# A change to a kernel

A Trainium2 kernel in raw Bass. Each change is traced through the code before it is run; then its result is given, and at the end why.

## The inputs

From the reference program:

~~~python
D_MODEL = 1024
BATCH = 1
SEQ = 512
DEPTH = 1
DEC_BATCH = 1
DEC_SEQ = 256
PAST_LEN = 128
D_MIX = D_MODEL
ATTN_WIDTH = D_MIX // 2
POOL_WIDTH = D_MIX - ATTN_WIDTH
V_HEAD_DIM = 128
MLA_HEADS = ATTN_WIDTH // V_HEAD_DIM
QK_NOPE_DIM = 128
QK_ROPE_DIM = 64
QK_DIM = QK_NOPE_DIM + QK_ROPE_DIM
Q_LORA_RANK = 384
KV_LORA_RANK = 256
ROPE_THETA = 10000.0
Q_BLOCK = 128
POOL_WINDOWS = (2, 4, 8, 16)
N_POOL_GROUPS = len(POOL_WINDOWS)
POOL_CH = POOL_WIDTH // N_POOL_GROUPS
IN_WIDTH = Q_LORA_RANK + KV_LORA_RANK + QK_ROPE_DIM + POOL_WIDTH
N_GROUPS = 4
EXPERTS_PER_GROUP = 8
N_EXPERTS = N_GROUPS * EXPERTS_PER_GROUP
TOP_K = 2
EXPERT_HIDDEN = 256
EPS = 1e-6
kernel_name = "hymba_mla_pool_hmoe_encoder"
_drawn_inputs = setup_inputs
def setup_inputs(seed: int = 0) -> dict:
    key = jax.random.key(seed)
    ks = jax.random.split(key, 22)
    f32 = jnp.float32
    def nrm(k, shape, fan_in):
        return jax.random.normal(k, shape, f32) * (fan_in ** -0.5)
    def gain(k, shape):
        return 1.0 + 0.1 * jax.random.normal(k, shape, f32)
    return {
        "x_prompt": jax.random.normal(ks[0], (BATCH, SEQ, D_MODEL), f32),
        "x_sample": jax.random.normal(ks[1], (DEC_BATCH, DEC_SEQ, D_MODEL), f32),
        "g_attn_norm": gain(ks[2], (DEPTH, D_MODEL)),
        "w_in": nrm(ks[3], (DEPTH, D_MODEL, IN_WIDTH), D_MODEL),
        "g_q_lat": gain(ks[4], (DEPTH, Q_LORA_RANK)),
        "g_kv_lat": gain(ks[5], (DEPTH, KV_LORA_RANK)),
        "w_uq": nrm(ks[6], (DEPTH, Q_LORA_RANK, MLA_HEADS * QK_DIM), Q_LORA_RANK),
        "w_ukv": nrm(ks[7], (DEPTH, KV_LORA_RANK, MLA_HEADS * (QK_NOPE_DIM + V_HEAD_DIM)), KV_LORA_RANK),
        "g_q_head": gain(ks[8], (DEPTH, QK_DIM)),
        "g_k_head": gain(ks[9], (DEPTH, QK_DIM)),
        "w_pool": nrm(ks[10], (DEPTH, N_POOL_GROUPS, POOL_CH, POOL_CH), POOL_CH),
        "pool_scale": gain(ks[11], (DEPTH, POOL_WIDTH)),
        "w_out": nrm(ks[12], (DEPTH, D_MIX, D_MODEL), D_MIX),
        "g_ffn_norm": gain(ks[13], (DEPTH, D_MODEL)),
        "w_group_router": nrm(ks[14], (DEPTH, D_MODEL, N_GROUPS), D_MODEL),
        "b_group_router": 0.01 * jax.random.normal(ks[15], (DEPTH, N_GROUPS), f32),
        "w_expert_router": nrm(ks[16], (DEPTH, D_MODEL, N_EXPERTS), D_MODEL),
        "b_expert_router": 0.01 * jax.random.normal(ks[17], (DEPTH, N_EXPERTS), f32),
        "w_gate": nrm(ks[18], (DEPTH, N_EXPERTS, D_MODEL, EXPERT_HIDDEN), D_MODEL),
        "w_up": nrm(ks[19], (DEPTH, N_EXPERTS, D_MODEL, EXPERT_HIDDEN), D_MODEL),
        "w_down": nrm(ks[20], (DEPTH, N_EXPERTS, EXPERT_HIDDEN, D_MODEL), EXPERT_HIDDEN),
    }
def setup_inputs(seed=0):
    import zlib
    import numpy as np
    out = dict(_drawn_inputs(seed))
    spreads = {}
    factors = {'g_q_lat': 3.152,
     'g_q_head': 3.731,
     'g_k_head': 3.481,
     'b_group_router': 46.914,
     'b_expert_router': 4.928}
    for name, (base, spread) in spreads.items():
        noise = np.random.default_rng([zlib.crc32(name.encode()), seed]).standard_normal(out[name].shape)
        drawn = base * np.exp(spread * noise) if base else spread * noise
        out[name] = __import__('jax').numpy.asarray(drawn.astype(out[name].dtype))
    for name, factor in factors.items():
        out[name] = (out[name] * factor).astype(out[name].dtype)
    return out
~~~

## The kernel

This version passes the check below. Parts that the changes do not touch are left out, as marked.

~~~python
from contextlib import ExitStack
import numpy as np
import concourse.bass as bass
from concourse import mybir
from concourse.alu_op_type import AluOpType as ALU
F32 = mybir.dt.float32
F32R = mybir.dt.float32r
BF16 = mybir.dt.bfloat16
I32 = mybir.dt.int32
U32 = mybir.dt.uint32
ACT = mybir.ActivationFunctionType
AX = mybir.AxisListType
P = 128
D = 1024
KD = D // P
SEQS = (512, 256)
T = sum(SEQS)
NT = T // P
FIRST = (0, SEQS[0] // P)
TILES = tuple(s // P for s in SEQS)
H = 4
DN, DR, DV = 128, 64, 128
DQK = DN + DR
RQ, RKV = 384, 256
KQ, KKV = RQ // P, RKV // P
NU = 512
NG, GC = 4, 128
# ... lines 28 to 31 left out
EG, EPG = 4, 8
E = EG * EPG
FH = 256
LANE = 64
PAIRS = E // 2
PASSES = T // LANE
# ... lines 38 to 40 left out
SCALE = float(DQK) ** -0.5
BIG = 1e30
C_ID, C_LTRI, C_IOTA = 0, P, 2 * P
# ... lines 44 to 46 left out
def host_constants():
# ... lines 48 to 56 left out
    rope = np.concatenate([cos, sin, cos, sin], -1).astype(np.float32)
# ... lines 58 to 68 left out
        for kind in range(3):
# ... lines 70 to 73 left out
    tokens = (np.arange(P)[:, None] + P * np.arange(NT)[None, :]).astype(np.int32)
    slots = np.broadcast_to((T + np.arange(2 * LANE))[None, :, None], (PASSES, 2 * LANE, PAIRS))
    slots = np.ascontiguousarray(slots.reshape(-1, 1).astype(np.int32))
    zeros = np.zeros((P, D), np.float32)
# ... lines 78 to 84 stand in the diff
        def sem(name):
            return ctx.enter_context(nc.semaphore(name))
        def region(size, *groups):
            got = []
            for group in groups:
                with ExitStack() as one:
                    used = 0
                    for name, shape, dt in group:
                        got.append(one.enter_context(nc.sbuf_tensor(name, shape, dt)))
                        used += (int(np.prod(shape[1:])) * (2 if dt == BF16 else 4) + 31) // 32 * 32
                    assert used <= size, (group[0][0], used, size)
            hold = group[0][0] + "_region"
# ... lines 97 to 110 stand in the diff
            W_BYTES,
            [("expert_w1", [P, 2, 3, 2 * D], F32)],
# ... lines 113 to 115 left out
        (qT, kT, w_in_hi, o_hi, pool_hi, w_out_hi, pool_lo0, w2, xT, s_act, hid, hT) = region(
            2 * H * T * 4 + KD * IN_W * 4,
            [("qT", [P, H, T], F32), ("kT", [P, H, T], F32), ("w_in_hi", [P, KD, IN_W], F32R)],
            [("o_hi", [P, H, T], F32R), ("pool_hi", [P, NG, T], F32R), ("w_out_hi", [P, KD, D], F32R),
# ... lines 120 to 134 stand in the diff
            [("w_uq_hi", [P, KQ, H * DQK], F32R), ("w_ukv_sb", [P, KKV, H * (DN + DV)], F32),
             ("x_sb", [P, 2, D], F32), ("aT_hi", [P, KD, P], F32R),
# ... lines 137 to 154 left out
        V_ATTN, V_Q, V_KV, V_NOPE, V_POOL = 0, KD, KD + KQ, KD + KQ + KKV, KD + KQ + KKV + 2
        ps = ctx.enter_context(nc.psum_tensor("ps", [P, 8, 512], F32))
        ident = consts[:, C_ID:C_ID + P]
# ... lines 158 to 162 left out
        gains_in, setup_dram = sem("gains_in"), sem("setup_dram")
# ... lines 164 to 167 left out
        x_res_in, g_ffn_in = sem("x_res_in"), sem("g_ffn_in")
# ... lines 169 to 185 left out
        s_ready, row_max, neg_max, exp_done, recip_done, p_done, p_tr = (
            sem(n) for n in ("s_ready", "row_max", "neg_max", "exp_done", "recip_done", "p_done", "p_tr"))
# ... lines 188 to 194 stand in the diff
        wts_done, val_done, slot_a_done, slot_b_done, slot_mm = (
# ... lines 196 to 202 stand in the diff
                self.o = o
                self.gathered = [sem(f"{prefix}gathered{b}") for b in range(3 if o == 0 else 1)]
                self.x_tr, self.x_act, self.x_dve = sem(prefix + "x_tr"), sem(prefix + "x_act"), sem(prefix + "x_dve")
                self.gu_mm, self.silu_done = sem(prefix + "gu_mm"), sem(prefix + "silu_done")
                self.gate_done, self.hid_done = sem(prefix + "gate_done"), sem(prefix + "hid_done")
                self.h_tr, self.hT_done, self.y_mm = sem(prefix + "h_tr"), sem(prefix + "hT_done"), sem(prefix + "y_mm")
                self.y_act, self.y_dve, self.added = sem(prefix + "y_act"), sem(prefix + "y_dve"), sem(prefix + "added")
        main, over = PassSignals("main_", 0), PassSignals("more_", 1)
# ... lines 211 to 222 left out
        def load_pair(sp, j, b, parts=range(6)):
            for n in parts:
                what, lane = n // 2, n % 2
                if n >= 3:
                    sp.wait_ge(part_in[n - 3], 16 * (j + 1))
                elif not (isinstance(j, int) and j == 0):
                    sp.wait_ge(part_in[n + 3], 16 * j)
                name, k = ("w_gate", "w_up", "w_down")[what], 2 if what == 2 else KD
                src = a[name][0, bass.ds(PAIRS * lane + j, 1)].rearrange("e (p k) f -> p (e k f)", k=k)
                sp.dma_start(weights[b][:, lane, what, :], src).then_inc(part_in[n], 16)
# ... lines 233 to 261 left out
        def pT_copy(eng, m, u):
# ... lines 263 to 267 left out
            dst = pT[:, u, 0:TILES[s], qt * P:(qt + 1) * P]
            src = ps[:, 4 + u, 0:SEQS[s]].rearrange("p (c t) -> p c t", c=TILES[s])
# ... lines 270 to 276 left out
        def o_copy(eng, m, u):
            eng.wait_ge(pv_done, 2 * last_of_head.index(m) + u + 1)
            place, n, h = o_place(m)
            if u == 0:
                eng.activation(o_hi[:, h, place], ps[:, 6, 0:n], ACT.Copy).then_inc(o_act, 1)
            else:
                eng.tensor_copy(o_hi[:, h + 1, place], ps[:, 7, 0:n]).then_inc(o_dve, 1)
        def o_split(dve, m):
            g = last_of_head.index(m)
            place, n, h = o_place(m)
            for u, high_done in ((1, o_dve), (0, o_act)):
# ... lines 288 to 294 stand in the diff
            def load_x(i):
                sp.dma_start(x_sb[:, i % 2, :], x_dram(i)).then_inc(x_in[i % 2], 16)
            load_x(0)
            sp.dma_start(consts[:, :], a["consts"]).then_inc(consts_in, 16)
            for k in range(KD):
                sp.dma_start(w_in_raw[:, k, :], a["w_in"][0, k * P:(k + 1) * P, :]).then_inc(w_row_in[k], 16)
# ... lines 301 to 313 stand in the diff
                small += [(g_rope[:, 2 * n, :], g.partition_broadcast(P)),
                          (g_rope[:, 2 * n + 1, 0:half], g[:, half:DR].partition_broadcast(P)),
                          (g_rope[:, 2 * n + 1, half:DR], g[:, 0:half].partition_broadcast(P))]
            with nc.allow_non_contiguous_dma(reason="a few hundred short rows"):
# ... lines 318 to 326 stand in the diff
                load_x(i)
            sp.wait_ge(kv_mm, NT)
# ... lines 329 to 337 left out
            for k in range(KD):
                if k >= 3:
                    sp.wait_ge(w_out_lo_done, k - 2)
# ... lines 341 to 379 stand in the diff
            sp.reg_mov(more, 0)
            def refill(j, b):
                todo = sp.value_load(counts_i[0:1, 3, bass.ds(j - 3, 1)], min_val=0, max_val=PASSES - 1)
                sp.reg_add(more, more, todo)
                passes = sp.snap(more)
                def used(kind):
                    sp.wait_ge(kind(main), j - 2)
                    sp.wait_ge(kind(over), passes)
# ... lines 388 to 397 left out
        def _(pe):
            def x_transposes(i):
# ... lines 400 to 403 left out
                for k in range(KD):
                    mm = pe.transpose(ps[:, k // 4, (k % 4) * P:(k % 4 + 1) * P], x_sb[:, i % 2, k * P:(k + 1) * P], ident)
                    if k % 4 == 3:
                        mm.then_inc(x_tr, 1)
            def split_product(dst, ks, l_hi, l_lo, r_hi, r_lo, first=True, last=True, lo_ready=None):
# ... lines 409 to 413 left out
                for k in ks:
                    mm = pe.matmul(dst, l_lo(k), r_hi(k), start=False, stop=(last and k == ks[-1]))
# ... lines 416 to 605 left out
            def out_part(i, n, pool_part):
# ... lines 607 to 616 left out
                mm = split_product(dst, range(H, KD), lambda k: pool_hi[:, k - H, t],
# ... lines 618 to 620 left out
            def h_transposes(i, half):
# ... lines 622 to 624 left out
                for k in range(4):
                    c = half * 512 + k * P
                    mm = pe.transpose(ps[:, 4, k * P:(k + 1) * P], h_sb[:, i % 2, c:c + P], ident)
                mm.then_inc(a2_tr, 1)
            def logits(i, half):
# ... lines 630 to 635 left out
                for k in range(4 * half, 4 * half + 4):
                    mm = pe.matmul(ps[:, 7, 0:EG + E], a2T[:, k, :], w_router[:, k, :], start=(k == 0), stop=(k == KD - 1))
                if half == 1:
                    mm.then_inc(lg_mm, 1)
            def ranks(i):
                pe.wait_ge(mask_done, i + 1)
                if i >= 1:
                    pe.wait_ge(pos_done, i)
                pe.matmul(ps[:, 6, 0:E], ones_bf, m_sum[:, 0, :], start=True, stop=False)
# ... lines 645 to 653 stand in the diff
                out_part(i, 0, False)
# ... lines 655 to 672 left out
            slots(NT - 1)
            pe.wait_ge(pos_done, NT)
            pe.matmul(ps[:, 6, 128:128 + E], ones_bf, m_sum[:, 0, :], start=True, stop=True).then_inc(total_mm, 1)
            pe.wait_ge(counts_done, 1)
# ... lines 677 to 684 stand in the diff
                pe.wait_ge(q.x_dve, n + 1)
                for g in range(2):
                    if q is main:
                        for lane in range(2):
                            pe.wait_ge(part_in[2 * g + lane], 16 * (n + 1))
                    for k in range(KD):
                        for lane in range(2):
                            r = slice(lane * LANE, (lane + 1) * LANE)
                            mm = pe.matmul(ps[r, 2, g * FH:(g + 1) * FH], xT[:, q.o, k, r], w_gu(b, lane, k, g),
                                           start=(k == 0), stop=(k == KD - 1))
                mm.then_inc(q.gu_mm, 1)
            def hidden_transposes(q, n):
                pe.wait_ge(q.hid_done, n + 1)
                for k in range(2):
                    mm = pe.transpose(ps[:, 3, k * P:(k + 1) * P], hid[:, q.o, k, :], ident)
                mm.then_inc(q.h_tr, 1)
            def down(q, b, n):
                pe.wait_ge(q.hT_done, n + 1)
                for half in range(2):
                    for k in range(2):
                        for lane in range(2):
                            r = slice(lane * LANE, (lane + 1) * LANE)
                            mm = pe.matmul(ps[r, 4 + half, :], hT[:, q.o, k, r], w_dn(b, lane, k, half),
# ... lines 708 to 733 left out
        def _(act):
# ... lines 735 to 767 left out
            for i in range(NT):
                S = stats[:, i, :]
# ... lines 770 to 814 left out
            for m, (s, hp, qt) in enumerate(units):
                n = SEQS[s]
                for u in range(2):
# ... lines 818 to 821 left out
                    act.activation(p_sb[:, w % 4, 0:n], ps[:, 2 * (m % 2) + u, 0:n], ACT.Exp, bias=a_stat[:, w % 4, 1:2],
                                   scale=SCALE, accum_out=a_stat[:, w % 4, 2:3]).then_inc(exp_done, 1)
# ... lines 824 to 840 left out
            def route_exps(i):
                act.wait_ge(exp_in, 2 * i + 1)
                if i >= 1:
                    act.wait_ge(wts_done, i)
                act.activation(route_f[:, 160:164], route_f[:, 128:132], ACT.Exp, bias=route_f[:, 176:177],
                               accum_out=route_f[:, 177:178]).then_inc(route_exp, 1)
                act.wait_ge(exp_in, 2 * i + 2)
                act.activation(route_f[:, 179:180], route_f[:, 178:179], ACT.Exp).then_inc(route_exp, 1)
            def square_h(i, half):
                act.wait_ge(h_done, 2 * i + half + 1)
                if i >= 1:
                    act.wait_ge(h_rstd, i)
                act.activation(h_junk[:, half * 512:(half + 1) * 512], h_sb[:, i % 2, half * 512:(half + 1) * 512], ACT.Square,
                               scale=1.0 / 32.0, accum_out=route_f[:, 400 + half:401 + half]).then_inc(h_sq, 1)
            def hT_out(i, half):
                act.wait_ge(a2_tr, 2 * i + half + 1)
                if i >= 1:
# ... lines 858 to 877 stand in the diff
                    route_exps(i - 1)
                hT_out(i, 0)
# ... lines 880 to 918 stand in the diff
            run_pairs(act, pair)
        @block.vector
        def _(dve):
            steps = {"rope": 0, "route": 0}
            def link(kind, signal, ins):
                steps[kind] += 1
                ins.then_inc(signal, 1)
                dve.wait_ge(signal, steps[kind])
# ... lines 927 to 957 left out
                link("rope", rope_step, dve.tensor_tensor(t[:, 1, :, half:DR], x[:, :, 0:half], hi, ALU.mult))
# ... lines 959 to 969 left out
            for i in range(NT):
                S = stats[:, i, :]
                pt = i - FIRST[0 if i < FIRST[1] else 1]
                cT_copy(i)
                if i == 0:
# ... lines 975 to 979 left out
                    dve.wait_ge(gains_in, 16 * N_GAINS)
                    for n in range(4):
# ... lines 982 to 987 stand in the diff
                    aT_low(i + 1)
                if i >= 1:
                    dve.wait_ge(r_tr, i)
                    dve.tensor_copy(rT[:, :, (i - 1) * P:i * P], ps[:, 7, :].rearrange("p (n t) -> p n t", n=4)).then_inc(rT_done, 1)
# ... lines 992 to 999 left out
                dve.tensor_tensor(q_x[:, :, :].rearrange("t (b h) w -> t b h w", b=2), q[:, :, :, DN:],
                                  r.to_broadcast([P, 2, 2, DR]), ALU.mult).then_inc(qx_done, 1)
# ... lines 1002 to 1060 left out
                                             scalar=gains[:, V_POOL + g:V_POOL + g + 1], in1=pool_hi[:, g, place].bitcast(F32),
                                             op0=ALU.mult, op1=ALU.subtract).then_inc(mix_done, 1)
# ... lines 1063 to 1087 stand in the diff
                dve.wait_ge(lg_mm, i + 1)
                dve.wait_ge(h_rstd, i + 1)
# ... lines 1090 to 1107 left out
                step(dve.max(RF[:, 144:152], RF[:, 192:192 + E]))
                dve.tensor_tensor(RF[:, 178:179], RF[:, 145:146], RF[:, 144:145], ALU.subtract).then_inc(exp_in, 1)
                step(dve.max_index(route_u[:, 8:16], RF[:, 144:152], RF[:, 192:192 + E]))
                step(dve.tensor_copy(RF[:, 182:184], route_u[:, 8:10]))
# ... lines 1112 to 1118 stand in the diff
                dve.tensor_scalar(RF[:, 188:189], RF[:, 182:183], float(PAIRS), float(LANE), ALU.is_ge, ALU.mult)
                step(dve.tensor_scalar(RF[:, 189:190], RF[:, 182:183], float(PAIRS), float(LANE * PAIRS - PAIRS), ALU.is_ge, ALU.mult))
            def route_weights(i):
# ... lines 1122 to 1134 stand in the diff
                dve.wait_ge(mask_done, i + 1)
                rank = ps[:, 6, 0:E]
                for c in range(2):
                    ins = dve.tensor_tensor_reduce(out=RF[:, 320 + E * c:320 + E * (c + 1)], in0=RF[:, 224 + E * c:224 + E * (c + 1)],
# ... lines 1139 to 1146 left out
                if i >= 1:
                    dve.wait_ge(slot_mm, i)
# ... lines 1149 to 1161 left out
            for i in range(NT):
# ... lines 1163 to 1166 left out
                residual(i, 1)
                if i >= 1:
# ... lines 1169 to 1176 stand in the diff
            table_place(NT - 1)
            dve.wait_ge(slot_mm, NT)
            for lane in range(2):
                r = slice(lane * LANE, (lane + 1) * LANE)
                dve.tensor_scalar(idx_all[r, 0:PAIRS], ps[r, 5, PAIRS * lane:PAIRS * (lane + 1)], spare_row[r], None,
                                  ALU.add).then_inc(idx_done, 1)
# ... lines 1183 to 1189 stand in the diff
            c = RF[0:1, 224:224 + E]
            link("route", route_step, dve.tensor_copy(c, ps[0:1, 6, 128:128 + E]))
            cp = c.rearrange("t (l j) -> t l j", l=2)
            link("route", route_step, dve.tensor_tensor(RF[0:1, 256:256 + PAIRS], cp[:, 0, :], cp[:, 1, :], ALU.max))
            link("route", route_step, dve.tensor_scalar(RF[0:1, 288:288 + PAIRS], RF[0:1, 256:256 + PAIRS], -1.0, 0.0, ALU.add, ALU.max))
            link("route", route_step, dve.tensor_copy(counts_i[0:1, 0, :], RF[0:1, 288:288 + PAIRS]))
            dve.tensor_scalar(counts_i[0:1, 3, :], counts_i[0:1, 0, :], 6, None, ALU.arith_shift_right).then_inc(counts_done, 1)
            dve.wait_ge(counts_done, 1)
            dve.wait_ge(idx_done, 5)
# ... lines 1199 to 1216 stand in the diff
                dve.wait_ge(q.h_tr, n + 1)
                dve.tensor_copy(hT[:, q.o, :, :], ps[:, 3, 0:FH].rearrange("p (k t) -> p k t", k=2)).then_inc(q.hT_done, 1)
            def y_copy(q, n, buf):
                dve.wait_ge(q.y_mm, n + 1)
                y_free(dve, q, n)
                dve.tensor_copy(y_sb[:, buf, 512:1024], ps[:, 5, :]).then_inc(q.y_dve, 1)
# ... lines 1223 to 1243 left out
        def _(pool):
            steps = [0]
            def step(ins):
# ... lines 1247 to 1252 stand in the diff
            def x_part(i):
                S = stats[:, i, :]
# ... lines 1255 to 1259 left out
            for i in range(NT):
                S = stats[:, i, :]
# ... lines 1262 to 1280 left out
            for k in range(KD):
                pool.wait_ge(w_out_hi_done, k + 1)
# ... lines 1283 to 1288 stand in the diff
                    pool.indirect_dma_start(
                        out=slot_table, out_offset=bass.IndirectOffsetOnAxis(ap=idx_pos[:, i, c:c + 1], axis=0),
                        in_=tok_ids[:, i:i + 1], in_offset=None).then_inc(slots_stored, 16)
            def h_part(i):
                pool.wait_ge(h_sq, 2 * (i + 1))
                step(pool.tensor_scalar(route_f[:, 402:403], route_f[:, 400:401], EPS, route_f[:, 401:402], ALU.add, ALU.add))
                pool.tensor_tensor(route_f[:, 404 + i:405 + i], route_f[:, 402:403], neg_half[:, 0:1], ALU.pow).then_inc(h_rstd, 1)
            for i in range(NT):
# ... lines 1297 to 1312 stand in the diff
            def more_gathers():
                gather(more_rows[:, :], table, idx_now[:, 6:7], over.gathered[0])
                gather(more_gate[:, :], gate_table, idx_now[:, 6:7], over.gathered[0])
# ... lines 1316 to 1319 left out
            def set_idx(col, j):
                pool.tensor_copy(idx_now[:, col:col + 1], idx_all[:, bass.ds(j, 1)]).then_inc(idx_set, 1)
# ... lines 1322 to 1328 left out
            def more_gather(j, p):
                src = slot_table.rearrange("(a s j) c -> a s (j c)", s=2 * LANE, j=PAIRS)
# ... lines 1331 to 1351 left out
            def pair(j, i, b, last):
# ... lines 1353 to 1372 left out
                if not last:
                    first_more_gather(j + 1)
            def add_count(j):
# ... lines 1376 to 1381 stand in the diff
            pool.wait_ge(counts_done, 1)
            pool.wait_ge(gates_stored, 16 * NT)
# ... lines 1384 to 1386 left out
            pool.wait_ge(main.added, 16 * PAIRS)
            pool.wait_ge(main.gathered[PAIRS % 3], 16 * (PAIRS // 3 + 1))
# ... lines 1389 to 1407 left out
~~~

## The check

Each version is built for the chip and then run in the instruction-level simulator with its race detector on. The run must end, and the outputs must be finite and agree with the reference within bounds. A version can fail by a data race, a semaphore race, a deadlock, NaN or inf, wrong values, a read of memory that it has not written, or a refusal by the build. The simulator fills memory that was never written with NaN and refuses most reads of bytes that still belong to an earlier tile. The race detector takes semaphore waits and drains, with what follows from them, as order. Queue order serves between TensorE's matmuls and transposes, except in the row-tile case below; on another engine it does not order a compute instruction's write after an earlier compute instruction's read, whatever the distance. It also counts as data races, when nothing orders them, two engines on one PSUM bank and 32-partition quadrant, reads included; two matmuls from different row tiles of one tiling mode into one bank and quadrant; and two Pool instructions in which different Q7 cores both read or both write the same 16 partitions, the cores being counted from each operand's start partition. A wait on an engine's compute instruction covers its earlier compute instructions. Most reads of SBUF or PSUM bytes last written under another tensor's name are refused, padding included.

## Change 1, to the kernel above

~~~diff
--- before.py
+++ after.py
@@ -78,7 +78,7 @@
     return {"consts": c, "rope": rope, "band": band.reshape(P, -1), "tokens": tokens, "slots": slots, "zeros": zeros}
 def build(nc, a, out):
     table = nc.dram_tensor("token_rows", [T, D], F32, kind="Internal").ap()
-    gate_table = nc.dram_tensor("token_gates", [T, E], F32, kind="Internal").ap()
+    gate_table = nc.dram_tensor("token_gates", [T, E + 1], F32, kind="Internal").ap()
     slot_table = nc.dram_tensor("slot_tokens", [PASSES * BLOCK, 1], I32, kind="Internal").ap()
     ctx = ExitStack()
     with ctx:
@@ -97,14 +97,15 @@
             ctx.enter_context(nc.sbuf_tensor(hold, [P, size // 4], F32))
             return got
         (consts, bf_consts, gains, tok_ids, neg_half, idx_pos, counts_i, m_sum, w_router, g_router,
-         idx_all, idx_more, idx_now, gate_all, gate, gate_rows) = region(
-            4448,
+         idx_all, idx_more, idx_now, gate_all, gate, gate_rows, g_x) = region(
+            4608,
             [("consts_sb", [P, C_W], F32), ("bf_consts", [P, 2, P], BF16), ("gains", [P, N_VEC], F32),
              ("tok_ids", [P, NT], I32), ("neg_half", [P, 8], F32),
              ("idx_pos", [P, NT, 2], I32), ("counts_i", [1, 4, PAIRS], I32), ("m_sum", [P, 2, E], BF16),
              ("w_router", [P, KD, EG + E], F32), ("g_router", [P, KD], F32),
              ("idx_all", [P, PAIRS + 1], I32), ("idx_more", [P, PAIRS], I32), ("idx_now", [P, 7], I32),
-             ("gate_all", [P, PAIRS], F32), ("gate", [P, 4], F32), ("gate_rows", [P, 2, E], F32)])
+             ("gate_all", [P, PAIRS, 2], F32), ("gate", [P, 4, 2], F32), ("gate_rows", [P, 2, E + 1], F32),
+             ("g_x", [P, KD], F32)])
         ATT_FLOATS = 12 * 512 + 2 * T + NG * 3 * BANDW + NG * GC + 16
         W_BYTES = 2 * (2 * KD * FH + 2 * D) * 4
         (w1, w_in_raw, w_uq_raw, w_in_lo, w_uq_lo, q_x, w_out_lo, o_lo, w_out_raw0) = region(
@@ -120,15 +121,15 @@
              ("pool_lo0", [P, 2, T], F32R)],
             [("expert_w2", [P, 2, 3, 2 * D], F32), ("xT", [P, 2, KD, P], F32), ("s_act", [P, 2, FH], F32),
              ("hid", [P, 2, 2, P], F32), ("hT", [P, 2, 2, P], F32)])
-        (rT, v_sb, u_sb, x_res, h_sb, rows, a2T, g_ffn, route_f, route_u, route_i, h_junk, r_bias, slot_a, slot_b,
+        (rT, v_sb, u_sb, x_res, h_sb, a2T, route_f, route_u, route_i, h_junk, r_bias, slot_a, slot_b,
          g_rows, more_rows, more_gate, y_sb) = region(
             3 * H * T * 4,
             [("rT", [P, 4, T], F32), ("v_sb", [P, NT, H * DV], F32), ("u_sb", [P, NT, NU], F32)],
-            [("x_res", [P, D], F32), ("h_sb", [P, 2, D], F32), ("rows", [P, 2, D], F32),
-             ("a2T", [P, KD, P], F32), ("g_ffn", [P, D], F32), ("route_f", [P, 420], F32),
+            [("x_res", [P, D], F32), ("h_sb", [P, 2, D], F32),
+             ("a2T", [P, KD, P], F32), ("route_f", [P, 420], F32),
              ("route_u", [P, 24], U32), ("route_i", [P, 2, 2], I32), ("h_junk", [P, D], F32), ("r_bias", [P, EG + E], F32),
-             ("slot_a", [P, 2, P], F32), ("slot_b", [P, 2, 2 * E], F32)],
-            [("g_rows", [P, 3, D], F32), ("more_rows", [P, D], F32), ("more_gate", [P, E], F32), ("y_sb", [P, 4, D], F32)])
+             ("slot_a", [P, 2, P], F32), ("slot_b", [P, 2, 3, E], F32)],
+            [("g_rows", [P, 3, D], F32), ("more_rows", [P, D], F32), ("more_gate", [P, E + 1], F32), ("y_sb", [P, 4, D], F32)])
         (w_uq_hi, w_ukv, x_sb, aT_hi, aT_lo, cn, cT_hi, cT_lo, cT_kv, junk, q_n, q_r, k_n, k_raw, k_r, rope_t, rope_k,
          rope_tab, stats, p_sb, pT, dT, band, w_pool, a_stat, w_out_raw1, w_out_raw2, _, pool_lo2, w0) = region(
             57472,
@@ -188,7 +189,7 @@
         pT_act, pT_dve = sem("pT_act"), sem("pT_dve")
         pv_done, o_act, o_dve, o_lo_done = sem("pv_done"), sem("o_act"), sem("o_dve"), sem("o_lo_done")
         d_mm, dT_done, mix_mm, mix_done = sem("d_mm"), sem("dT_done"), sem("mix_mm"), sem("mix_done")
-        o_mm, h_done, h_sq, h_rstd, a2_done = (sem(n) for n in ("o_mm", "h_done", "h_sq", "h_rstd", "a2_done"))
+        o_mm, h_done, h_sq, h_rstd = (sem(n) for n in ("o_mm", "h_done", "h_sq", "h_rstd"))
         a2_tr, a2T_done, lg_mm, lg_bias = (sem(n) for n in ("a2_tr", "a2T_done", "lg_mm", "lg_bias"))
         route_step, route_exp, exp_in = (sem(n) for n in ("route_step", "route_exp", "exp_in"))
         mask_done, rank_mm, pos_done, gates_done = (sem(n) for n in ("mask_done", "rank_mm", "pos_done", "gates_done"))
@@ -196,7 +197,7 @@
             sem(n) for n in ("wts_done", "val_done", "slot_a_done", "slot_b_done", "slot_mm"))
         h_stored, rows_stored, gates_stored, slots_stored = (
             sem(n) for n in ("h_stored", "rows_stored", "gates_stored", "slots_stored"))
-        total_mm, counts_done, last_scaled = sem("total_mm"), sem("counts_done"), sem("last_scaled")
+        total_mm, counts_done, router_in = sem("total_mm"), sem("counts_done"), sem("router_in")
         idx_done, idx_rest_in, idx_set = sem("idx_done"), sem("idx_rest_in"), sem("idx_set")
         class PassSignals:
             def __init__(self, prefix, o):
@@ -288,7 +289,8 @@
                 dve.wait_ge(high_done, g + 1)
                 dve.tensor_tensor(o_lo[:, h + u, place], ps[:, 6 + u, 0:n], o_hi[:, h + u, place].bitcast(F32),
                                   ALU.subtract).then_inc(o_lo_done, 1)
-        N_GAINS = 11
+        N_GAINS = 7
+        N_ROUTER = 5
         block = ctx.enter_context(nc.Block())
         @block.sync
         def _(sp):
@@ -301,13 +303,7 @@
             load_x(1)
             sp.dma_start(w_uq_raw[:, :, :], a["w_uq"][0].rearrange("(k p) n -> p k n", k=KQ)).then_inc(w_uq_in, 16)
             sp.dma_start(w_ukv[:, :, :], a["w_ukv"][0].rearrange("(k p) n -> p k n", k=KKV)).then_inc(w_ukv_in, 16)
-            small = [
-                (rope_tab[:, :, :, :].rearrange("p n t r -> p (n t r)"), a["rope"]),
-                (tok_ids[:, :], a["tokens"]),
-                (w_router[:, :, 0:EG], a["w_group_router"][0].rearrange("(k p) n -> p k n", k=KD)),
-                (w_router[:, :, EG:], a["w_expert_router"][0].rearrange("(k p) n -> p k n", k=KD)),
-                (g_router[:, :], a["g_ffn_norm"][0].rearrange("(k p) -> p k", k=KD)),
-            ]
+            small = [(rope_tab[:, :, :, :].rearrange("p n t r -> p (n t r)"), a["rope"])]
             half = DR // 2
             for n, name in enumerate(("g_q_head", "g_k_head")):
                 g = a[name][0:1, DN:DQK]
@@ -318,9 +314,6 @@
                 for dst, src in small:
                     sp.dma_start(dst, src).then_inc(gains_in, 16)
             assert len(small) == N_GAINS
-            sp.dma_start(slot_table.rearrange("(a b) c -> a (b c)", a=P),
-                         a["slots"].rearrange("(a b) c -> a (b c)", a=P)).then_inc(setup_dram, 16)
-            sp.dma_start(out[T:T + P, :], a["zeros"]).then_inc(setup_dram, 16)
             for i in range(2, NT):
                 sp.wait_ge(x_sq, i - 1)
                 sp.wait_ge(x_tr, 2 * (i - 1))
@@ -341,39 +334,18 @@
                 sp.dma_start(w_out_raw[k % 3][:, :], a["w_out"][0, k * P:(k + 1) * P, :]).then_inc(w_row_in[k], 16)
             sp.wait_ge(d_mm, NG)
             sp.dma_start(x_res[:, :], x_dram(0)).then_inc(x_res_in, 16)
-            sp.dma_start(g_ffn[:, :], a["g_ffn_norm"].partition_broadcast(P)).then_inc(g_ffn_in, 16)
             sp.dma_start(r_bias[:, 0:EG], a["b_group_router"].partition_broadcast(P)).then_inc(g_ffn_in, 16)
             sp.dma_start(r_bias[:, EG:], a["b_expert_router"].partition_broadcast(P)).then_inc(g_ffn_in, 16)
             sp.wait_ge(mix_mm, NG)
             sp.wait_ge(dT_done, 2 * NG)
             sp.wait_ge(w_out_lo_done, KD)
             load_pair(sp, 0, 0)
-            def store_rows(i):
-                sp.wait_ge(a2_done, i + 1)
-                if i >= 1:
-                    sp.wait_ge(rows_stored, 16 * i)
-                sp.dma_start(table[i * P:(i + 1) * P, :], rows[:, i % 2, :]).then_inc(rows_stored, 16)
-            def store_gates(i):
-                sp.wait_ge(gates_done, i + 1)
-                if i >= 1:
-                    sp.wait_ge(gates_stored, 16 * i)
-                sp.dma_start(gate_table[i * P:(i + 1) * P, :], gate_rows[:, i % 2, :]).then_inc(gates_stored, 16)
             for i in range(NT):
                 sp.wait_ge(h_done, 2 * (i + 1))
                 sp.dma_start(out[i * P:(i + 1) * P, :], h_sb[:, i % 2, :]).then_inc(h_stored, 16)
                 if i + 1 < NT:
                     sp.dma_start(x_res[:, :], x_dram(i + 1)).then_inc(x_res_in, 16)
-                else:
-                    load_pair(sp, 1, 1, range(2))
-                if i >= 1:
-                    store_rows(i - 1)
-                if i >= 2:
-                    store_gates(i - 2)
-            store_rows(NT - 1)
-            store_gates(NT - 2)
-            store_gates(NT - 1)
-            sp.wait_ge(main.gathered[0], 16)
-            load_pair(sp, 1, 1, range(2, 6))
+            load_pair(sp, 1, 1)
             load_pair(sp, 2, 2)
             sp.wait_ge(counts_done, 1)
             more = sp.alloc_register("more_total")
@@ -645,9 +617,9 @@
                 pe.matmul(ps[:, 6, 0:E], ltri_bf, m_sum[:, 1, :], start=False, stop=True).then_inc(rank_mm, 1)
             def slots(i):
                 pe.wait_ge(slot_a_done, i + 1)
-                pe.wait_ge(slot_b_done, 2 * (i + 1))
+                pe.wait_ge(slot_b_done, 3 * (i + 1))
                 for c in range(2):
-                    mm = pe.matmul(ps[:, 5, 0:2 * E], slot_a[:, c, :], slot_b[:, c, :], start=(i == 0 and c == 0),
+                    mm = pe.matmul(ps[:, 5, 0:3 * E], slot_a[:, c, :], slot_b[:, c, :, :].rearrange("t n e -> t (n e)"), start=(i == 0 and c == 0),
                                    stop=(i == NT - 1 and c == 1))
                 mm.then_inc(slot_mm, 1)
             for i in range(NT):
@@ -677,8 +649,9 @@
             def gather_transposes(q, src, landed, uses):
                 pe.wait_ge(landed, 16 * uses)
                 banks = 0 if q is main else 6
+                blocks = src.rearrange("t (p k) -> t k p", k=KD)
                 for k in range(KD):
-                    mm = pe.transpose(ps[:, banks + k // 4, (k % 4) * P:(k % 4 + 1) * P], src[:, k * P:(k + 1) * P], ident)
+                    mm = pe.transpose(ps[:, banks + k // 4, (k % 4) * P:(k % 4 + 1) * P], blocks[:, k, :], ident)
                 mm.then_inc(q.x_tr, 1)
             def gate_up(q, b, n):
                 pe.wait_ge(q.x_act, n + 1)
@@ -858,20 +831,30 @@
                     act.wait_ge(lg_mm, i)
                 act.activation(a2T[:, 4 * half:4 * half + 4, :], ps[:, 4, :].rearrange("p (k t) -> p k t", k=4),
                                ACT.Copy).then_inc(a2T_done, 1)
+            def store_row(i):
+                if i >= 1:
+                    act.wait_ge(rows_stored, 16 * i)
+                act.dma_start(table[i * P:(i + 1) * P, :], h_sb[:, i % 2, :]).then_inc(rows_stored, 16)
+            def store_gates(i):
+                act.wait_ge(gates_done, i + 1)
+                if i >= 1:
+                    act.wait_ge(gates_stored, 16 * i)
+                act.dma_start(gate_table[i * P:(i + 1) * P, :], gate_rows[:, i % 2, :]).then_inc(gates_stored, 16)
+            def slot_part(i, n, col):
+                for c in range(2):
+                    ins = act.activation(slot_b[:, c, n, :], route_f[:, 224 + E * c:224 + E * (c + 1)], ACT.Copy,
+                                         scale=route_f[:, col(c):col(c) + 1])
+                ins.then_inc(slot_b_done, 1)
             def slot_gates(i):
+                act.wait_ge(mask_done, i + 1)
+                if i >= 1:
+                    act.wait_ge(slot_mm, i)
+                slot_part(i, 2, lambda c: 404 + i)
                 act.wait_ge(wts_done, i + 1)
-                if i >= 1:
-                    act.wait_ge(slot_mm, i)
-                for c in range(2):
-                    ins = act.activation(slot_b[:, c, E:2 * E], route_f[:, 224 + E * c:224 + E * (c + 1)], ACT.Copy,
-                                         scale=route_f[:, 185 + c:186 + c])
-                ins.then_inc(slot_b_done, 1)
+                slot_part(i, 1, lambda c: 410 + c)
             def slot_values(i):
                 act.wait_ge(val_done, i + 1)
-                for c in range(2):
-                    ins = act.activation(slot_b[:, c, 0:E], route_f[:, 224 + E * c:224 + E * (c + 1)], ACT.Copy,
-                                         scale=route_f[:, 396 + c:397 + c])
-                ins.then_inc(slot_b_done, 1)
+                slot_part(i, 0, lambda c: 396 + c)
             for i in range(NT):
                 square_h(i, 0)
                 if i >= 1:
@@ -880,39 +863,40 @@
                 if i >= 1:
                     slot_gates(i - 1)
                 square_h(i, 1)
+                store_row(i)
                 hT_out(i, 1)
                 if i >= 1:
                     slot_values(i - 1)
+                    store_gates(i - 1)
             last = NT - 1
-            act.wait_ge(h_rstd, NT)
-            act.wait_ge(h_sq, 2 * NT)
-            act.activation(h_junk[:, :].rearrange("t (k p) -> t p k", k=KD),
-                           h_sb[:, last % 2, :].rearrange("t (p k) -> t p k", k=KD), ACT.Copy,
-                           scale=route_f[:, 404 + last:405 + last]).then_inc(last_scaled, 1)
             route_exps(last)
             slot_gates(last)
             slot_values(last)
+            store_gates(last)
             act.wait_ge(counts_done, 1)
             def x_copy(q, n):
                 act.wait_ge(q.x_tr, n + 1)
                 bank = 0 if q is main else 6
-                act.activation(xT[:, q.o, 0:4, :], ps[:, bank, :].rearrange("p (k t) -> p k t", k=4), ACT.Copy).then_inc(q.x_act, 1)
-            def silu(q, n):
+                for k in range(4):
+                    ins = act.activation(xT[:, q.o, k, :], ps[:, bank, k * P:(k + 1) * P], ACT.Copy, scale=g_x[:, k:k + 1])
+                ins.then_inc(q.x_act, 1)
+            def silu(q, n, g):
                 act.wait_ge(q.gu_mm, n + 1)
-                act.activation(s_act[:, q.o, :], ps[:, 2, 0:FH], ACT.Silu).then_inc(q.silu_done, 1)
+                act.wait_ge(q.gate_done, (n + 1) if q is main else 3 * (n + 1))
+                act.activation(s_act[:, q.o, :], ps[:, 2, 0:FH], ACT.Silu, scale=gate[:, g, 1:2]).then_inc(q.silu_done, 1)
             def y_copy(q, n, buf):
                 act.wait_ge(q.y_mm, n + 1)
                 y_free(act, q, n)
                 act.activation(y_sb[:, buf, 0:512], ps[:, 4, :], ACT.Copy).then_inc(q.y_act, 1)
             more_passes = passes_counter(act)
             def pair(j, i, b, last):
-                silu(main, j)
+                silu(main, j, b)
                 if not last:
                     x_copy(main, j + 1)
                 y_copy(main, j, b)
                 def again(n, p):
                     x_copy(over, n)
-                    silu(over, n)
+                    silu(over, n, 3)
                     y_copy(over, n, 3)
                 more_passes(j, again)
             x_copy(main, 0)
@@ -982,6 +966,8 @@
                         dve.tensor_tensor(rope_tab[:, n, :, :], rope_tab[:, n, :, :],
                                           g_rope[:, n, :].unsqueeze(1).to_broadcast([P, 4, DR]), ALU.mult).then_inc(tables_set, 1)
                     dve.wait_ge(tables_set, 4)
+                if i == 1:
+                    dve.wait_ge(router_in, 16 * N_ROUTER)
                     dve.tensor_tensor(w_router[:, :, :], w_router[:, :, :],
                                       g_router[:, :].unsqueeze(2).to_broadcast([P, KD, EG + E]), ALU.mult).then_inc(tables_set, 1)
                 if 1 <= i < NT - 1:
@@ -1063,25 +1049,18 @@
             RF = route_f
             dve.wait_ge(d_mm, NG)
             dve.memset(RF[:, 128:136], -3e38).then_inc(bf_set, 1)
-            dve.wait_ge(g_ffn_in, 48)
+            dve.wait_ge(g_ffn_in, 32)
             def residual(i, n):
                 if n == 0:
                     dve.wait_ge(x_res_in, 16 * (i + 1))
                     if i >= 2:
                         dve.wait_ge(h_stored, 16 * (i - 1))
-                        dve.wait_ge(a2_done, i - 1)
+                        dve.wait_ge(rows_stored, 16 * (i - 1))
                         dve.wait_ge(h_sq, 2 * (i - 1))
                         dve.wait_ge(a2_tr, 2 * (i - 1))
                 dve.wait_ge(o_mm, 2 * i + n + 1)
                 dve.tensor_tensor(h_sb[:, i % 2, n * 512:(n + 1) * 512], ps[:, 2 * (i % 2) + n, :], x_res[:, n * 512:(n + 1) * 512],
                                   ALU.add).then_inc(h_done, 1)
-            def second_norm(i):
-                dve.wait_ge(h_rstd, i + 1)
-                if i >= 2:
-                    dve.wait_ge(rows_stored, 16 * (i - 1))
-                dve.scalar_tensor_tensor(out=rows[:, i % 2, 0:D].rearrange("t (k p) -> t p k", k=KD),
-                                         in0=h_sb[:, i % 2, :].rearrange("t (p k) -> t p k", k=KD), scalar=route_f[:, 404 + i:405 + i],
-                                         in1=g_ffn[:, :].rearrange("t (p k) -> t p k", k=KD), op0=ALU.mult, op1=ALU.mult).then_inc(a2_done, 1)
             def step(ins):
                 link("route", route_step, ins)
             def route(i):
@@ -1112,7 +1091,7 @@
                 if i >= 1:
                     dve.wait_ge(rank_mm, i)
                     dve.wait_ge(pos_done, i)
-                    dve.wait_ge(slot_b_done, 2 * i)
+                    dve.wait_ge(slot_b_done, 3 * i)
                 dve.tensor_scalar(RF[:, 224:224 + E], iota, RF[:, 182:183], None, ALU.is_equal)
                 step(dve.tensor_scalar(RF[:, 256:256 + E], iota, RF[:, 183:184], None, ALU.is_equal))
                 dve.tensor_tensor(m_sum[:, 1, :], RF[:, 224:224 + E], RF[:, 256:256 + E], ALU.add).then_inc(mask_done, 1)
@@ -1122,13 +1101,15 @@
                 dve.wait_ge(route_exp, 2 * (i + 1))
                 step(dve.tensor_scalar(RF[:, 184:185], RF[:, 179:180], 1.0, RF[:, 177:178], ALU.add, ALU.mult))
                 step(dve.reciprocal(RF[:, 185:186], RF[:, 184:185]))
-                dve.tensor_tensor(RF[:, 186:187], RF[:, 185:186], RF[:, 179:180], ALU.mult).then_inc(wts_done, 1)
+                step(dve.tensor_tensor(RF[:, 410:411], RF[:, 185:186], RF[:, 404 + i:405 + i], ALU.mult))
+                dve.tensor_tensor(RF[:, 411:412], RF[:, 410:411], RF[:, 179:180], ALU.mult).then_inc(wts_done, 1)
             def gate_row(i):
                 dve.wait_ge(wts_done, i + 1)
                 if i >= 2:
                     dve.wait_ge(gates_stored, 16 * (i - 1))
-                step(dve.tensor_scalar(RF[:, 288:288 + E], RF[:, 256:256 + E], RF[:, 186:187], None, ALU.mult))
-                dve.scalar_tensor_tensor(out=gate_rows[:, i % 2, :], in0=RF[:, 224:224 + E], scalar=RF[:, 185:186],
+                dve.tensor_copy(gate_rows[:, i % 2, E:], RF[:, 404 + i:405 + i])
+                step(dve.tensor_scalar(RF[:, 288:288 + E], RF[:, 256:256 + E], RF[:, 411:412], None, ALU.mult))
+                dve.scalar_tensor_tensor(out=gate_rows[:, i % 2, 0:E], in0=RF[:, 224:224 + E], scalar=RF[:, 410:411],
                                          in1=RF[:, 288:288 + E], op0=ALU.mult, op1=ALU.add).then_inc(gates_done, 1)
             def slot_of(i):
                 dve.wait_ge(rank_mm, i + 1)
@@ -1169,8 +1150,6 @@
                     slot_of(i - 1)
                     table_place(i - 1)
                     gate_row(i - 1)
-                if i + 1 < NT:
-                    second_norm(i)
             route(NT - 1)
             route_weights(NT - 1)
             slot_of(NT - 1)
@@ -1183,7 +1162,8 @@
             dve.tensor_copy(idx_all[:, PAIRS:], spare_row).then_inc(idx_done, 1)
             for lane in range(2):
                 r = slice(lane * LANE, (lane + 1) * LANE)
-                dve.tensor_copy(gate_all[r, :], ps[r, 5, E + PAIRS * lane:E + PAIRS * (lane + 1)]).then_inc(idx_done, 1)
+                dve.tensor_copy(gate_all[r, :, :].rearrange("t j n -> t n j"),
+                                ps[r, 5, E:3 * E].rearrange("t (n e) -> t n e", n=2)[:, :, PAIRS * lane:PAIRS * (lane + 1)]).then_inc(idx_done, 1)
             gate_row(NT - 1)
             dve.wait_ge(total_mm, 1)
             dve.wait_ge(gates_done, NT)
@@ -1199,18 +1179,20 @@
             def x_copy(q, n):
                 dve.wait_ge(q.x_tr, n + 1)
                 bank = 1 if q is main else 7
-                dve.tensor_copy(xT[:, q.o, 4:8, :], ps[:, bank, :].rearrange("p (k t) -> p k t", k=4)).then_inc(q.x_dve, 1)
+                dve.tensor_tensor(xT[:, q.o, 4:8, :], ps[:, bank, :].rearrange("p (k t) -> p k t", k=4),
+                                  g_x[:, 4:8].unsqueeze(2).to_broadcast([P, 4, P]), ALU.mult).then_inc(q.x_dve, 1)
             def gates(j, g):
-                dve.tensor_copy(gate[:, g:g + 1], gate_all[:, bass.ds(j, 1)]).then_inc(main.gate_done, 1)
+                dve.tensor_copy(gate[:, g:g + 1, :], gate_all[:, bass.ds(j, 1), :]).then_inc(main.gate_done, 1)
             def more_gates(j):
                 for lane in range(2):
                     r = slice(lane * LANE, (lane + 1) * LANE)
-                    dve.tensor_copy(gate[r, 3:4], more_gate[r, bass.ds(j + PAIRS * lane, 1)]).then_inc(over.gate_done, 1)
+                    dve.tensor_copy(gate[r, 3, 0:1], more_gate[r, bass.ds(j + PAIRS * lane, 1)]).then_inc(over.gate_done, 1)
+                dve.tensor_copy(gate[:, 3, 1:2], more_gate[:, E:]).then_inc(over.gate_done, 1)
             def hidden(q, n, g):
                 dve.wait_ge(q.silu_done, n + 1)
-                dve.wait_ge(q.gate_done, (n + 1) if q is main else 2 * (n + 1))
+                dve.wait_ge(q.gate_done, (n + 1) if q is main else 3 * (n + 1))
                 dve.scalar_tensor_tensor(out=hid[:, q.o, :, :].rearrange("t k p -> t p k"),
-                                         in0=s_act[:, q.o, :].rearrange("t (p k) -> t p k", k=2), scalar=gate[:, g:g + 1],
+                                         in0=s_act[:, q.o, :].rearrange("t (p k) -> t p k", k=2), scalar=gate[:, g, 0:1],
                                          in1=ps[:, 2, FH:2 * FH].rearrange("t (p k) -> t p k", k=2),
                                          op0=ALU.mult, op1=ALU.mult).then_inc(q.hid_done, 1)
             def hT_copy(q, n):
@@ -1247,6 +1229,16 @@
                 steps[0] += 1
                 ins.then_inc(stat_step, 1)
                 pool.wait_ge(stat_step, steps[0])
+            with nc.allow_non_contiguous_dma(reason="short rows"):
+                for dst, src in ((tok_ids[:, :], a["tokens"]),
+                                 (w_router[:, :, 0:EG], a["w_group_router"][0].rearrange("(k p) n -> p k n", k=KD)),
+                                 (w_router[:, :, EG:], a["w_expert_router"][0].rearrange("(k p) n -> p k n", k=KD)),
+                                 (g_router[:, :], a["g_ffn_norm"][0].rearrange("(k p) -> p k", k=KD)),
+                                 (g_x[:, :], a["g_ffn_norm"][0].rearrange("(p k) -> p k", k=KD))):
+                    pool.dma_start(dst, src).then_inc(router_in, 16)
+            pool.dma_start(slot_table.rearrange("(a b) c -> a (b c)", a=P),
+                           a["slots"].rearrange("(a b) c -> a (b c)", a=P)).then_inc(setup_dram, 16)
+            pool.dma_start(out[T:T + P, :], a["zeros"]).then_inc(setup_dram, 16)
             step(pool.memset(neg_half[:, :], -0.5))
             def power(dst, src, n):
                 return pool.tensor_tensor(dst, src, neg_half[:, 0:n], ALU.pow)
@@ -1283,6 +1275,7 @@
                 pool.tensor_tensor(w_out_lo[:, k, :], w_out_raw[k % 3][:, :], w_out_hi[:, k, :].bitcast(F32),
                                    ALU.subtract).then_inc(w_out_lo_done, 1)
             pool.wait_ge(setup_dram, 32)
+            pool.wait_ge(router_in, 16 * N_ROUTER)
             def fill_slots(i):
                 pool.wait_ge(pos_done, i + 1)
                 for c in range(2):
@@ -1297,16 +1290,9 @@
                 h_part(i)
                 if i >= 2:
                     fill_slots(i - 2)
-            last = NT - 1
-            pool.wait_ge(last_scaled, 1)
-            pool.wait_ge(rows_stored, 16 * (last - 1))
-            pool.tensor_tensor(rows[:, last % 2, :].rearrange("t (k p) -> t k p", k=KD),
-                               h_junk[:, :].rearrange("t (k p) -> t k p", k=KD),
-                               g_ffn[:, :].rearrange("t (p k) -> t k p", k=KD), ALU.mult).then_inc(a2_done, 1)
             fill_slots(NT - 2)
             pool.wait_ge(idx_done, 3)
             pool.wait_ge(rows_stored, 16 * NT)
-            pool.wait_ge(h_stored, 16 * NT)
             def gather(dst, src, idx, done):
                 pool.indirect_dma_start(out=dst, out_offset=None, in_=src, in_offset=bass.IndirectOffsetOnAxis(ap=idx, axis=0),
                                         bounds_check=T - 1, oob_is_err=False).then_inc(done, 16)
@@ -1376,6 +1362,7 @@
                 return 2 * PAIRS - 1 if isinstance(j, int) and j == PAIRS - 1 else 2 * j + 2
             gather(g_rows[:, 0, :], table, idx_all[:, 0:1], main.gathered[0])
             gather(g_rows[:, 1, :], table, idx_all[:, 1:2], main.gathered[1])
+            pool.wait_ge(h_stored, 16 * NT)
             fill_slots(NT - 1)
             pool.wait_ge(slots_stored, 2 * NT * 16)
             pool.dma_start(idx_more[:, :], slot_table[BLOCK:2 * BLOCK, :].rearrange("(s j) c -> s (j c)", j=PAIRS)).then_inc(idx_rest_in, 16)
~~~

### Trace

1. Hunks in order.
- `gate_table` grows to `[T, E + 1]`.
- Region one goes from 4448 to 4608 bytes, with `gate_all`, `gate` and `gate_rows` wider and `g_x` new.
- Region four loses `rows` and `g_ffn`, and widens `slot_b` and `more_gate`.
- `a2_done` and `last_scaled` go, and `router_in` comes. `N_GAINS` becomes 7 and `N_ROUTER` 5.
- SP loses the small loads, the setup DMAs and the row and gate stores. `load_pair(sp, 1, 1)` runs whole.
- PE `slots` uses 96 columns of bank 5. `gather_transposes` reads strided blocks.
- ACT gains `store_row`, `store_gates` and `slot_part`. `x_copy` scales by `g_x`, and `silu` scales by `gate`.
- DVE drops `second_norm`, uses columns 410 and 411, and copies gate pairs; over-pass gates count 3.
- Pool issues the router and setup DMAs, and `wait_ge(h_stored, 16 * NT)` moves behind two gathers.

2. Does region one fit? `gate_all` adds 64 bytes, `gate` stays at 32 after rounding, `gate_rows` goes from 256 to 264, rounded 288 (+32), and `g_x` adds 32. The sum is +128, so at most 4576 against 4608. The five regions visible are 4608 + 49152 + 63488 + 36864 + 57472 = 211584 bytes. The Trainium skill gives about 208 KiB usable. It fits by about 1,200, barring allocations on lines left out.

3. Region four, middle group: `x_res` 0–4096, `h_sb` 4096–12288, `a2T` to 16384, `route_f` to 18080, `route_u` to 18176, `route_i` to 18208, `h_junk` to 22304, `r_bias` to 22464, `slot_a` to 23488, `slot_b` to 24256. Last group: `g_rows` 0–12288, `more_rows` to 16384, `more_gate` to 16544, `y_sb` to 32928. All are below 36864. Now `more_gate` with its padding lies on `route_f[:, 0:40]` and `y_sb[:, 0]` on the rest. Can an old reader of `route_f` be late? The first `y_sb` write waits for `y_mm`, which descends from `idx_done`, `counts_done` and ACT's own `x_act`. The chain passes the last DVE and ACT reads. `more_gate` is gathered after Pool's `wait_ge(counts_done, 1)`, again behind them.

4. The moved wait: `g_rows[:, 1, :]` occupies bytes 4096–8192, exactly `h_sb[:, 0, :]`. Tile 4 is its last user, and SP's out store of tile 4 reads it. Pool waits `rows_stored` 96 (ACT's DMAs) and `idx_done` 3, but `h_stored` 96 only after that gather. DVE's largest wait on `h_stored` is `16 * (i - 1)` = 64 at i = 5, covering stores 0 to 3. Is store 4 ordered otherwise?

5. SP issues store 4 and then `x_res` load 5 on the same queue. `residual(5, 0)` waits `x_res_in` 96, which that load posts. DVE then leads to `idx_done` and to Pool. So store 4 is covered only if a wait on a later DMA of a queue covers the earlier one. The Trainium skill warns that completion is not FIFO per issuing engine, so on silicon this is no proof. The check's account says a wait on an engine's compute instruction covers its earlier compute instructions.

6. A printed fact bears on how the detector reads this. In the version that passes, `residual(i, 0)` waits `x_res_in` at `16 * (i + 1)` and then `h_stored` at `16 * (i - 1)`, with no wait at store i-1's own count, though SP has issued it on `h_done` 2i. Were the SP DMAs unordered, store i-1 could meet that wait in place of i-2, which is a semaphore race, and that version is free of one. The detector therefore appears to let the waited `x_res_in` count of load i cover store i-1, issued ahead of it on the SP queue, which would cover store 4 by load 5. This is an inference and stays the main exposure. `g_rows[:, 0]` lies on `x_res`, whose readers precede `idx_done`. Slot 2, on tile 5's buffer, comes after the wait.

7. `store_row(i)` follows `square_h(i, 1)`, whose wait is `h_done >= 2i + 2`, so both halves are written. Overwriting by `residual(i)` waits `rows_stored` `16 * (i - 1)`: for i = 2 store 0, for i = 5 stores 0 to 3. Each store first waits `16 * i`, so the increments do not overlap. `store_gates` is serialised likewise, and `gate_row(i)` waits `16 * (i - 1)`.

8. Deadlock on ACT? In trip i, `slot_gates(i - 1)` needs `mask_done` i, `slot_mm` i-1 and `wts_done` i. The second needs `slot_b_done` 3(i-1), completed by ACT in trip i-1. `gates_done` i comes from DVE's `gate_row(i - 1)`, whose stored wait looks two tiles back. The last `store_gates(5)` needs `gates_done` 6, incremented before DVE's `counts_done`. No cycle appears in the printed lines.

9. Slot counts: `slot_part` increments once per call, three per tile. PE waits `3 * (i + 1)`, and DVE waits `3 * i` before new masks. Column `404 + i` comes from Pool; DVE waits `h_rstd` in `route` before `mask_done`, so ACT's read is ordered. Columns 410 and 411 are rewritten in `route_weights(i + 1)`, after `route(i + 1)` waited for `slot_b_done` and linked DVE's own older reads. `route_f` has 420 columns.

10. Arithmetic: the table holds raw h. With r the reciprocal RMS, x is h times `g_x`, silu sees r times the gate product, and `hid` multiplies the up product by probability times r. That equals the former normalised form. Block k takes elements p·8+k; `g_x` from "(p k)" holds g[p·8+k]; the old `rows` order gave the same `xT`.

11. Copying `gate_all`: the source `ps[r, 5, E:3 * E]`, split n=2 and sliced to 16, is [64, 2, 16], matching the rearranged destination. Matmul start for 96 columns is still on i = 0, c = 0. `silu` waits main `gate_done` n+1 or over 3(n+1), with one plus two copies counted in `more_gates`. Rewriting `gate` is safe against ACT's read because `hidden` waits `silu_done`. Pool's wait before refilling `more_gate` is left out.

12. First writes: `g_x`, `w_router` and `tok_ids` are loaded by Pool DMAs on `router_in` 5 × 16. DVE waits 80 at i == 1, Pool waits before `fill_slots`, and ACT reads `g_x` after `counts_done`. `setup_dram` still reaches 32. `load_pair(1, 1)` follows `h_done` 12, so the `o_lo` and `w_out_lo` matmuls have finished.

13. The riskiest access is the gather into `g_rows[:, 1, :]` over tile 4's out store. What orders it is `dve.wait_ge(x_res_in, 16 * (i + 1))` at i = 5, provided the detector lets load 5's completion cover store 4 ahead of it, which the tolerated `h_stored` waits suggest. If it does not, a data race is the failure met first. Nothing else found fails, so a pass is forecast with real doubt.

Verdict before the run: it passes the check (chance of passing: 60 in 100).

### Result

The version passed the check. It also gave the right result on a Trainium2 chip.

## Why change 1 passed

A near version deadlocked:

~~~text
DeadlockException: Deadlock detected!
simulate(): machine quiescent with 51 timeline(s) still parked — deadlock:
  core 0 I-124: parked on SemWait { wait: SyncWait { sync_type: semaphore, id: 192, ant_name: Some("h_done"), wait_mode: sem_ge_imm, wait_value: Some(2), wait_reg: None }, receive_overhead_ns: 0 }
  core 0 I-1547: parked on SemWait { wait: SyncWait { sync_type: semaphore, id: 192, ant_name: Some("h_done"), wait_mode: sem_ge_imm, wait_value: Some(1), wait_reg: None }, receive_overhead_ns: 29 }
~~~

From that version to this one:

~~~diff
--- before.py
+++ after.py
@@ -1050,5 +1050,5 @@
             dve.wait_ge(d_mm, NG)
             dve.memset(RF[:, 128:136], -3e38).then_inc(bf_set, 1)
-            dve.wait_ge(g_ffn_in, 48)
+            dve.wait_ge(g_ffn_in, 32)
             def residual(i, n):
                 if n == 0:
~~~

The easiest place to break was a count left behind by a removed load. Change 1 deletes `sp.dma_start(g_ffn[:, :], ...)`, which was one of three DMAs that incremented `g_ffn_in` by 16. The two `r_bias` loads remain, so the printed code can raise it only to 32.

The DVE line before `residual` now reads `dve.wait_ge(g_ffn_in, 32)`. The rule comes from the code: a wait is met only if the increments in the program reach its value.

The near version differs only in that line and asks for 48. DVE would stop there before the first `residual(0, 0)`, so `h_done` would stay at 0. Its message fits: one instruction is parked on `h_done` at 2 and another at 1. I-124 is likely SP's `sp.wait_ge(h_done, 2 * (i + 1))` at i = 0. I-1547 is likely PE's wait in `h_transposes(0, 0)`, on a left-out line, although ACT's `act.wait_ge(h_done, 2 * i + half + 1)` in `square_h(0, 0)` waits on the same value. The two printed lines show the effect; the DVE wait is the cause.

In the kernel before the change the third DMA protected the 48.

The gather into `g_rows[:, 1, :]` over tile 4's out store is the other exposure. It is ordered through `dve.wait_ge(x_res_in, 16 * (i + 1))` at i = 5, because load 5 follows store 4 on the SP queue.

The trace in hindsight. The pass rested on step 13's account of the second gather. The count that the near version breaks was not examined: step 8's "No cycle appears" covers only ACT's slot and gate waits, and no step recounts `g_ffn_in`, 2 × 16 = 32. Step 1's "SP loses the small loads" is too broad: four of them move to Pool and seven, the new `N_GAINS`, stay on SP, and the step does not name the removed `g_ffn` load.

Step 5 is false in "on silicon this is no proof". The Trainium skill's page on DMA says that within one queue of one engine a later completion guarantees an earlier descriptor has finished reading. Store 4 only reads `h_sb`, and both transfers span 128 partitions, so likely k = 16 for each; `x_dram` is left out.

Step 6 was an inference about the detector; the pass agrees with it. The space doubt of step 2 is settled. Step 11's refill of `more_gate` rested on left-out lines.

To carry over. When a change removes a DMA that increments a shared semaphore, recount the remaining increments against each wait on that semaphore. When it also moves a wait on a store, find which later completion on the same queue still covers the store's read.
